# A change to a kernel

A Trainium2 kernel in Tile for eight cores. Each change is traced through the code before it is run; then its result is given, and at the end why.

## The inputs

From the reference program:

~~~python
D_MODEL = 1024
BATCH = 1
SEQ = 256
DEPTH = 1
HEAD_DIM = 64
A_HEADS = D_MODEL // (2 * HEAD_DIM)
A_KV_HEADS = 2
A_GROUP = A_HEADS // A_KV_HEADS
A_WIDTH = A_HEADS * HEAD_DIM
A_KV_WIDTH = A_KV_HEADS * HEAD_DIM
WINDOW = 128
B_HEADS = D_MODEL // (2 * HEAD_DIM)
B_WIDTH = B_HEADS * HEAD_DIM
MOBA_BLOCK = 256
MOBA_TOPK = 3
MOBA_CHUNK = 64
N_BUCKETS = 32
MAX_DISTANCE = 128
DN_ALPHA = (2.0 * DEPTH) ** 0.25
DN_BETA = (8.0 * DEPTH) ** -0.25
LN_EPS = 1e-5
NEG = -1e30
ATTN_SCALE = HEAD_DIM ** -0.5
IN_SIZES = (A_WIDTH, A_KV_WIDTH, A_KV_WIDTH, A_WIDTH,
            B_WIDTH, B_WIDTH, B_WIDTH, B_WIDTH,
            D_MODEL, D_MODEL)
IN_TOTAL = sum(IN_SIZES)
kernel_name = "hybrid_swa_sink_moba_gated_deepnorm"
_drawn_inputs = setup_float32
def setup_float32(seed: int = 0) -> dict:
    key = jax.random.key(0)
    ks = jax.random.split(key, 20)
    x = jax.random.normal(ks[0], (BATCH, SEQ, D_MODEL), jnp.float32)
    col_scale = (1.0, 1.0, DN_BETA, 1.0, 1.0, 1.0, DN_BETA, 1.0, 1.0, 1.0)
    blocks = [jax.random.normal(ks[1 + i], (DEPTH, D_MODEL, n), jnp.float32) * (D_MODEL ** -0.5 * s)
              for i, (n, s) in enumerate(zip(IN_SIZES, col_scale))]
    w_in = jnp.concatenate(blocks, axis=-1)
    b_gate = 0.1 * jax.random.normal(ks[11], (DEPTH, 2 * D_MODEL), jnp.float32)
    sinks = 0.5 * jax.random.normal(ks[12], (DEPTH, A_HEADS), jnp.float32)
    rel_table = 0.5 * jax.random.normal(ks[13], (N_BUCKETS, A_HEADS + B_HEADS), jnp.float32)
    w_out_a = jax.random.normal(ks[14], (DEPTH, A_WIDTH, D_MODEL), jnp.float32) * (A_WIDTH ** -0.5 * DN_BETA)
    w_out_b = jax.random.normal(ks[15], (DEPTH, B_WIDTH, D_MODEL), jnp.float32) * (B_WIDTH ** -0.5 * DN_BETA)
    w_out = jax.random.normal(ks[16], (DEPTH, D_MODEL, D_MODEL), jnp.float32) * (D_MODEL ** -0.5 * DN_BETA)
    ln_gamma = 1.0 + 0.01 * jax.random.normal(ks[17], (DEPTH, D_MODEL), jnp.float32)
    ln_beta = 0.01 * jax.random.normal(ks[18], (DEPTH, D_MODEL), jnp.float32)
    return {"x": x, "w_in": w_in, "b_gate": b_gate, "sinks": sinks, "rel_table": rel_table,
            "w_out_a": w_out_a, "w_out_b": w_out_b, "w_out": w_out,
            "ln_gamma": ln_gamma, "ln_beta": ln_beta}
def setup_float32(seed=0):
    import zlib
    import numpy as np
    out = dict(_drawn_inputs(seed))
    spreads = {}
    factors = {'b_gate': 8.0,
     'sinks': 8.0,
     'rel_table': 8.0,
     'w_out_a': 4.368,
     'w_out_b': 4.12,
     'w_out': 3.023,
     'ln_gamma': 5.739,
     'ln_beta': 5.802}
    for name, (base, spread) in spreads.items():
        noise = np.random.default_rng([zlib.crc32(name.encode()), seed]).standard_normal(out[name].shape)
        drawn = base * np.exp(spread * noise) if base else spread * noise
        out[name] = __import__('jax').numpy.asarray(drawn.astype(out[name].dtype))
    for name, factor in factors.items():
        out[name] = (out[name] * factor).astype(out[name].dtype)
    return out
def setup_inputs():
    return {k: jnp.asarray(v).astype(jnp.bfloat16) for k, v in setup_float32(0).items()}
~~~

## The kernel

This version passes the check below.

~~~python
import math
import numpy as np
import concourse.bass as bass
from concourse import mybir
BF = mybir.dt.bfloat16
F32 = mybir.dt.float32
ACT = mybir.ActivationFunctionType
ALU = mybir.AluOpType
AX = mybir.AxisListType
CORES = ("core_a", "core_b", "hbm")
QUAD = ("core_b", "hbm")
GROUPS = [list(range(8))]
NEG = -1e30
ALPHA = 2.0 ** 0.25
LN_EPS = 1e-5
UW = 385
C_SEL4, C_SELT, C_HOT = 0, 128, 192
def input_shard_spec():
    return {
        "rel_table": (None, CORES),
        "b_gate": (None, CORES),
        "sinks": (None, QUAD),
        "w_out_a": (None, None, QUAD),
        "w_out_b": (None, None, QUAD),
        "w_out": (None, QUAD, None),
    }
def _bucket(n):
    n = np.maximum(n, 0)
    nf = np.maximum(n, 1).astype(np.float32)
    large = 16 + (np.log(nf / np.float32(16)) / np.float32(math.log(8.0)) * np.float32(16)).astype(np.int32)
    large = np.minimum(large, 31)
    return np.where(n < 16, n, large)
def _constants():
    import ml_dtypes
    bf = np.zeros((128, C_HOT + 2 * UW), np.float32)
    for g in range(4):
        bf[g, C_SEL4 + 32 * g:C_SEL4 + 32 * g + 32] = 1.0
    p = np.arange(128)
    for t in range(2):
        for a in range(16):
            bf[p % 16 == a, C_SELT + 32 * t + 16 * t + a] = 1.0
    dist = 255 - np.arange(UW)
    b = _bucket(dist)
    for s in range(UW - 1):
        for h in range(2):
            if dist[s] >= 0:
                bf[b[s], C_HOT + h * UW + s] = 1.0
            if dist[s] < 0 or (h == 0 and dist[s] >= 128):
                bf[32, C_HOT + h * UW + s] = NEG
    bf[32, C_HOT + 2 * UW - 1] = NEG
    f = ((p[:, None] % 32) == (p[None, :] % 32)) / 1024.0
    return bf.astype(ml_dtypes.bfloat16), f.astype(np.float32)
def kernel(tc, ins, outs):
    nc = tc.nc
    x = ins["x"][0]
    w_in = ins["w_in"][0]
    out = outs[0][0]
    cbf_np, cf_np = _constants()
    cbf_d = nc.inline_tensor(cbf_np, name="cbf")
    cf_d = nc.inline_tensor(cf_np, name="cf32")
    with tc.sbuf_pool(name="sb", bufs=1) as sb, tc.psum_pool(name="ps", bufs=1) as psp, tc.manual_schedule():
        def T(shape, dtype, name):
            return sb.tile(shape, dtype, name=name)
        def P(bank, name, shape=(128, 512), dtype=F32):
            return psp.tile(list(shape), dtype, name=name, tag=f"bank{bank}")
        yall = T([128, 8, 256], BF, "yall")
        acc = T([128, 2, 1024], BF, "acc")
        fall = T([128, 8, 256], BF, "fall")
        HALF = [slice(0, 64), slice(64, 128)]
        CS = [slice(0, 512), slice(512, 1024)]
        PIECES = [(0, 0, 512), (0, 512, 512), (1, 0, 512), (1, 512, 256), (1, 768, 256)]
        GS = [slice(32 * g, 32 * g + 32) for g in range(4)]
        pid = nc.sync.partition_id()
        tab = T([33, 2], BF, "tab")
        xs = T([128, 2, 1024], BF, "xs")
        cbf = T([128, C_HOT], BF, "cbf_s")
        hot = T([33, 2 * UW], BF, "hot")
        sk = T([2, 1], BF, "sk")
        ident = T([128, 128], BF, "ident")
        anti = T([128, 128], BF, "anti")
        nc.scalar.dma_start(out=xs[:, 0, :], in_=x[0:128, :])
        nc.scalar.dma_start(out=hot[:], in_=cbf_d[0:33, C_HOT:])
        nc.scalar.dma_start(out=xs[:, 1, :], in_=x[128:256, :])
        nc.gpsimd.dma_start(out=tab[0:32, :], in_=ins["rel_table"][:, :])
        nc.gpsimd.dma_start(out=sk[:], in_=ins["sinks"].rearrange("o h -> h o"))
        sel4 = cbf[0:4, C_SEL4:C_SEL4 + 128]
        warm = T([128, 512], BF, "warm")
        onesq = T([128, 128], BF, "onesq")
        nc.gpsimd.memset(onesq[:], 1.0)
        nc.gpsimd.affine_select(ident[:], onesq[:], pattern=[[1, 128]], compare_op=ALU.is_equal, fill=0.0, base=0, channel_multiplier=-1)
        nc.gpsimd.affine_select(anti[:], onesq[:], pattern=[[1, 128]], compare_op=ALU.is_equal, fill=0.0, base=-127, channel_multiplier=1)
        nc.vector.memset(warm[:], 0.0)
        nc.vector.memset(tab[32:33, :], 1.0)
        head = T([2, 2, 128], BF, "head")
        nc.gpsimd.affine_select(head[:], onesq[0:2, 0:128].unsqueeze(1).to_broadcast([2, 2, 128]), pattern=[[1, 2], [0, 128]], compare_op=ALU.is_equal, fill=0.0, base=0, channel_multiplier=-1)
        warm2 = T([128, 1], F32, "warm2")
        nc.scalar.activation(warm2[:], warm[:, 0:1], ACT.Exp)
        wq = T([128, 8, 8, 64], BF, "wq")
        wsrc = w_in.rearrange("(k p) c -> p k c", p=128)
        bgall = T([1, 256], BF, "bgall")
        b2 = pid // 4
        b1 = (pid // 2) % 2
        b21 = (b2 + b1) // 2
        b20 = (b2 + pid % 2) // 2
        QA, QB, KA, KB, ZA, ZB, VA, VB = range(8)
        ALLK = slice(0, 8)
        def load(slot, start, ks=ALLK, n=1):
            nc.sync.dma_start(out=wq[:, ks, slot:slot + n, :].rearrange("p k s c -> p k (s c)"), in_=wsrc[:, ks, bass.ds(start, 64 * n)])
        kcol = 512 + 1280 * b2 + 64 * b1 + 192 * b21 + 128 * b20
        vcol = kcol + 128 + 384 * b2
        qcol = 128 * pid + 768 * b2
        load(QA, qcol, slice(0, 4), 2)
        load(QA, qcol, slice(4, 8), 2)
        load(KA, kcol, slice(0, 5))
        load(KB, kcol + 64 * b2, slice(0, 5))
        load(KA, kcol, slice(5, 8))
        load(KB, kcol + 64 * b2, slice(5, 8))
        w_ps = P(7, "w_ps")
        def keep_warm(n):
            for i in range(n):
                nc.tensor.matmul(w_ps[:], lhsT=warm[:, 0:128], rhs=warm[:], start=True, stop=True)
        pid_pe = nc.tensor.partition_id()
        keep_warm(3)
        xT = T([128, 8, 256], BF, "xT")
        XS = [slice(0, 5), slice(5, 8)]
        xps = [[P(2 * a + b, f"xp{a}{b}", (128, XS[b].stop - XS[b].start, 128), BF) for b in range(2)] for a in range(2)]
        def transposed_x(a):
            for b in range(2):
                for kk in range(XS[b].start, XS[b].stop):
                    nc.tensor.transpose(xps[a][b][:, kk - XS[b].start, :], xs[:, a, 128 * kk:128 * kk + 128], ident[:])
            ts = slice(128 * a, 128 * a + 128)
            nc.vector.tensor_copy(xT[:, XS[0], ts], xps[a][0][:])
            nc.scalar.copy(xT[:, XS[1], ts], xps[a][1][:])
        transposed_x(0)
        ub = T([2, UW], BF, "ub")
        hank = T([128, 2, 256], BF, "hank")
        up = P(4, "u_ps")
        nc.tensor.matmul(up[0:2, 0:UW], lhsT=tab[:], rhs=hot[:, bass.ds(pid_pe // 4 * UW, UW)], start=True, stop=True)
        nc.scalar.copy(ub[:], up[0:2, 0:UW])
        skm = T([2, 1], BF, "skm")
        zcol = 768 + 1536 * b2 + 128 * pid
        load(ZA, zcol, slice(0, 4), 2)
        for s in range(2):
            src = ub[s:s + 1, :]
            win = bass.AP(tensor=src.tensor, offset=src.offset, ap=[src.ap[0], [1, 128], [1, 256]])
            (nc.gpsimd if s == 0 else nc.sync).dma_start(out=hank[:, s, :], in_=win)
        nc.vector.tensor_tensor(skm[:], ub[:, UW - 1:UW], sk[:], ALU.add)
        load(ZA, zcol, slice(4, 8), 2)
        load(VA, vcol)
        load(VB, vcol + 64 * b2)
        nc.gpsimd.dma_start(out=bgall[:], in_=ins["b_gate"][:, :])
        wg = T([128, 8, 256], BF, "wg")
        for ks in (slice(0, 4), slice(4, 8)):
            nc.sync.dma_start(out=wg[:, ks, :], in_=wsrc[:, ks, bass.ds(3328 + 256 * pid, 256)])
        wo = T([128, 4, 256], BF, "wo")
        with tc.If(pid < 4) as cmp:
            nc.sync.dma_start(out=wo[:], in_=ins["w_out_a"][0].rearrange("(j p) c -> p j c", p=128))
        with cmp.Else():
            nc.sync.dma_start(out=wo[:], in_=ins["w_out_b"][0].rearrange("(j p) c -> p j c", p=128))
        wout = T([128, 2, 1024], BF, "wout")
        wos = ins["w_out"][0].rearrange("(b p) c -> p b c", p=128)
        nc.sync.dma_start(out=wout[:, :, CS[0]], in_=wos[:, :, CS[0]])
        transposed_x(1)
        with tc.collective(
            replica_groups=GROUPS,
            shared_outs=[yall[HALF[0]], yall[HALF[1]], *[acc[:, t, lo:lo + n] for t, lo, n in PIECES], *[fall[g] for g in GS]],
            sems=11,
        ) as cc:
            def proj(slot, name, bank):
                ps = P(bank, name)
                for k in range(8):
                    nc.tensor.matmul(ps[:, 0:256], lhsT=wq[:, k, slot:slot + 2, :].rearrange("p s c -> p (s c)"), rhs=xT[:, k, :], start=(k == 0), stop=(k == 7))
                return ps
            qT = T([128, 256], BF, "qT")
            kT = T([128, 256], BF, "kT")
            sps = [[P(4, "s_ps0", (128, 257)), P(5, "s_ps1", (128, 257))], [P(2, "r_ps0", (128, 129)), P(3, "r_ps1", (128, 129))]]
            SW = [[257, 257], [129, 129]]
            BN = [256, 128]
            def scores_bias(s, b):
                n = BN[b]
                nc.tensor.matmul(sps[b][s][:, 0:n], lhsT=anti[:], rhs=hank[:, s, 256 - n:256], start=False, stop=True)
            def scores_qk(s, b):
                hs, n = HALF[s], BN[b]
                qs = slice(128, 256) if b == 0 else slice(0, 128)
                nc.tensor.matmul(sps[b][s][:, 0:n], lhsT=qT[hs, qs], rhs=kT[hs, 0:n], start=True, stop=False)
            nm = [T([128, 2], F32, f"nm{s}") for s in range(2)]
            pr = [[T([128, SW[b][s]], BF, f"pr{b}{s}") for s in range(2)] for b in range(2)]
            sm = [T([128, 2], F32, f"sm{s}") for s in range(2)]
            def softmax_max(s, b):
                nc.vector.tensor_reduce(nm[s][:, b:b + 1], sps[b][s][:], axis=AX.X, op=ALU.max, negate=True)
            def softmax_exp(s, b):
                nc.scalar.activation(pr[b][s][:], sps[b][s][:], ACT.Exp, bias=nm[s][:, b:b + 1], scale=1.0, accum_out=sm[s][:, b:b + 1])
            dg = [T([128, 2, 128], BF, f"dg{s}") for s in range(2)]
            ri = [T([128, 2], F32, f"ri{s}") for s in range(2)]
            def softmax_diag(s, b):
                nc.vector.reciprocal(ri[s][:, b:b + 1], sm[s][:, b:b + 1])
                nc.vector.tensor_scalar(dg[s][:, b, :], ident[:], ri[s][:, b:b + 1], 0.5, ALU.mult, ALU.mult)
            q_ps = P(6, "q_ps")
            for t in range(2):
                for k in range(8):
                    nc.tensor.matmul(q_ps[:, 128 * t:128 * t + 128], lhsT=wq[:, k, QA:QB + 1, :].rearrange("p s c -> p (s c)"), rhs=xT[:, k, 128 * t:128 * t + 128], start=(k == 0), stop=(k == 7))
            nc.scalar.mul(qT[:], q_ps[:, 0:256], 0.125)
            for b in range(2):
                for s in range(2):
                    nc.tensor.matmul(sps[b][s][:, BN[b]:BN[b] + 1], lhsT=head[:, s, :], rhs=skm[:], start=True, stop=True)
            kps = [P(0, "k_ps0", (128, 128)), P(1, "k_ps1", (128, 128))]
            for k in range(8):
                for t in range(2):
                    nc.tensor.matmul(kps[t][:], lhsT=wq[:, k, KA:KB + 1, :].rearrange("p s c -> p (s c)"), rhs=xT[:, k, 128 * t:128 * t + 128], start=(k == 0), stop=(k == 7))
            nc.vector.tensor_copy(kT[:, 0:128], kps[0][:])
            nc.scalar.copy(kT[:, 128:256], kps[1][:])
            for b in range(2):
                for s in range(2):
                    scores_qk(s, b)
            for s in range(2):
                for b in range(2):
                    scores_bias(s, b)
            for s in range(2):
                for b in range(2):
                    softmax_max(s, b)
                    softmax_exp(s, b)
            z_ps = proj(ZA, "z_ps", 1)
            zt = T([128, 256], F32, "zt")
            tps = [P(2, "t_ps0"), P(3, "t_ps1")]
            vps = [P(6, "v_psa"), P(0, "v_psb")]
            yps = [P(4, "y_ps0"), P(5, "y_ps1")]
            pt = [T([128, 384], BF, f"pt{s}") for s in range(2)]
            V = T([128, 2, 2, 64], BF, "V")
            sz = T([128, 256], BF, "sz")
            yT = T([128, 256], BF, "yT")
            def transposed_p(s):
                nc.tensor.matmul(tps[s][:, 128:256], lhsT=pr[0][s][:, 0:128], rhs=dg[s][:, 0, :], start=True, stop=True)
                nc.tensor.matmul(tps[s][:, 256:384], lhsT=pr[0][s][:, 128:256], rhs=dg[s][:, 0, :], start=True, stop=True)
                nc.tensor.matmul(tps[s][:, 0:128], lhsT=pr[1][s][:, 0:128], rhs=dg[s][:, 1, :], start=True, stop=True)
            def values(s):
                for t in range(2):
                    for k in range(8):
                        nc.tensor.matmul(vps[s][:, 64 * t:64 * t + 64], lhsT=xT[:, k, 128 * t:128 * t + 128], rhs=wq[:, k, VA + s, :], start=(k == 0), stop=(k == 7))
            def copied_v(s):
                nc.vector.tensor_copy(V[:, s], vps[s][:, 0:128].rearrange("p (t c) -> p t c", t=2))
            def attended(s):
                hs = HALF[s]
                nc.tensor.matmul(yps[s][hs, 0:256], lhsT=V[:, s, 0, :], rhs=pt[s][:, 0:256], start=True, stop=False)
                nc.tensor.matmul(yps[s][hs, 128:256], lhsT=V[:, s, 1, :], rhs=pt[s][:, 256:384], start=False, stop=True)
            def sent(s):
                hs = HALF[s]
                nc.vector.tensor_tensor(yT[hs, :], yps[s][hs, 0:256], sz[hs, :], ALU.mult)
                inc = cc.remote_dma_broadcast_einops(yall[hs], yT[hs, :], remote_sem=cc.sems[s], repeat="R p f -> S p R f")
                cc.wait_inc(cc.sems[s], inc, acquire=[yall[hs]])
            for s in range(2):
                for b in range(2):
                    softmax_diag(s, b)
            nc.scalar.activation(zt[:], z_ps[:, 0:256], ACT.Tanh, scale=0.5)
            for s in range(2):
                values(s)
                transposed_p(s)
                nc.scalar.copy(pt[s][:], tps[s][:, 0:384])
            copied_v(0)
            nc.vector.scalar_tensor_tensor(sz[:], zt[:], 1.0, z_ps[:, 0:256], ALU.add, ALU.mult)
            copied_v(1)
            attended(0)
            sent(0)
            attended(1)
            sent(1)
            xr = T([32, 1024], BF, "xr")
            nc.vector.tensor_copy(wout[64:65, 0:1, 512:513], yT[64:65, 0:1])
            nc.sync.dma_start(out=wout[:, :, CS[1]], in_=wos[:, :, CS[1]])
            nc.sync.dma_start(out=xr[:], in_=x[bass.ds(pid * 32, 32), :])
            cf = T([128, 128], F32, "cf_s")
            gb = T([4, 2, 256], BF, "gb")
            nc.gpsimd.dma_start(out=gb[:, 0, :], in_=ins["ln_gamma"][0].rearrange("(g c) -> g c", g=4))
            nc.gpsimd.dma_start(out=gb[:, 1, :], in_=ins["ln_beta"][0].rearrange("(g c) -> g c", g=4))
            nc.gpsimd.dma_start(out=cbf[:], in_=cbf_d[:, 0:C_HOT])
            nc.gpsimd.dma_start(out=cf[:], in_=cf_d[:])
            gt = T([128, 2, 256], F32, "gt")
            gps = [P(1, "g_ps0"), P(6, "g_ps1")]
            hb_ps = P(2, "hb_ps")
            for j in range(2):
                nc.tensor.matmul(hb_ps[:, j:j + 1], lhsT=bgall[:, 128 * j:128 * j + 128], rhs=onesq[0:1, 0:1], start=True, stop=True)
            hb = T([128, 2], F32, "hb")
            nc.scalar.mul(hb[:], hb_ps[:, 0:2], 0.5)
            for j in range(2):
                for k in range(8):
                    nc.tensor.matmul(gps[j][:, 0:256], lhsT=wg[:, k, 128 * j:128 * j + 128], rhs=xT[:, k, :], start=(k == 0), stop=(k == 7))
                nc.scalar.activation(gt[:, j, :], gps[j][:, 0:256], ACT.Tanh, bias=hb[:, j:j + 1], scale=0.5)
            warm3 = T([128, 1], F32, "warm3")
            nc.scalar.activation(warm3[:], warm2[:], ACT.Sqrt)
            o_ps = [[P(2, "o00"), P(3, "o01")], [P(4, "o10"), P(5, "o11")]]
            mg = T([128, 2, 2, 128], BF, "mg")
            PB = {(0, 0): 0, (0, 512): 1, (0, 768): 7, (1, 0): 6, (1, 256): 4, (1, 512): 2, (1, 768): 3}
            def tile_of(ap, t):
                return ap.rearrange("p (s t a) -> p t s a", t=2, a=16)[:, t]
            def rows(ap):
                return ap.rearrange("p (s a) -> p s a", a=16)
            def projected(base):
                for t in range(2):
                    for cb in range(2):
                        for j in range(4):
                            nc.tensor.matmul(o_ps[t][cb][:, 0:128], lhsT=wo[:, j, 128 * cb:128 * cb + 128], rhs=tile_of(yall[:, base + j, :], t), start=(j == 0), stop=(j == 3))
            with tc.If(pid_pe < 4) as cmp:
                projected(0)
            with cmp.Else():
                projected(4)
            for t in range(2):
                for cb in range(2):
                    nc.vector.scalar_tensor_tensor(rows(mg[:, cb, t]), tile_of(gt[:, cb, :], t), 1.0, rows(o_ps[t][cb][:, 0:128]), ALU.add, ALU.mult)
            pb = T([128, 2, 1024], BF, "pb")
            kscale = 0.5 / ALPHA
            def partial(t, lo, n, evict):
                dst = P(PB[t, lo], f"p{t}_{lo}", (128, n))
                for cb in range(2):
                    nc.tensor.matmul(dst[:], lhsT=mg[:, cb, t], rhs=wout[:, cb, lo:lo + n], start=(cb == 0), stop=(cb == 1))
                if evict is nc.scalar:
                    nc.scalar.mul(pb[:, t, lo:lo + n], dst[:], kscale)
                else:
                    nc.vector.tensor_scalar(pb[:, t, lo:lo + n], dst[:], kscale, None, ALU.mult)
            partial(0, 0, 512, nc.scalar)
            partial(0, 512, 256, nc.vector)
            partial(0, 768, 256, nc.scalar)
            partial(1, 0, 256, nc.vector)
            partial(1, 256, 256, nc.scalar)
            partial(1, 512, 256, nc.vector)
            partial(1, 768, 256, nc.scalar)
            def exchanged(i):
                t, lo, n = PIECES[i]
                inc = cc.remote_dma_broadcast_einops(acc[:, t, lo:lo + n], pb[:, t, lo:lo + n], remote_sem=cc.sems[2 + i], rearrange="R (S a) c -> S (R a) c")
                cc.wait_inc(cc.sems[2 + i], inc, acquire=[acc[:, t, lo:lo + n]])
            for i in range(5):
                exchanged(i)
            gb_ps = P(0, "gb_ps")
            nc.tensor.matmul(gb_ps[:], lhsT=sel4, rhs=gb[:].rearrange("p a c -> p (a c)"), start=True, stop=True)
            gbb = T([128, 2, 256], BF, "gbb")
            nc.scalar.copy(gbb[:], gb_ps[:])
            fps = [P(4, "f_psa", (128, 256)), P(5, "f_psb", (128, 256))]
            for f_ps in fps:
                for g in range(4):
                    nc.tensor.matmul(f_ps[GS[g], :], lhsT=ident[0:32, 0:32], rhs=xr[:, 256 * g:256 * g + 256], start=True, stop=False, tile_position=(0, 32 * g))
            m_ps = P(3, "m_ps", (128, 1))
            e_ps = P(1, "e_ps", (128, 1))
            for t, lo, n in PIECES:
                for f_ps in fps:
                    for g in range(lo // 256, (lo + n) // 256):
                        nc.tensor.matmul(f_ps[GS[g], :], lhsT=cbf[:, C_SELT + 32 * t:C_SELT + 32 * t + 32], rhs=acc[:, t, 256 * g:256 * g + 256], start=False, stop=(t == 1), tile_position=(0, 32 * g))
            st = [T([128, 1], F32, "st0"), T([128, 1], F32, "st1")]
            sq = T([128, 256], F32, "sq")
            nc.scalar.activation(sq[:], fps[0][:], ACT.Square, accum_out=st[1][:])
            nc.vector.tensor_reduce(st[0][:], fps[1][:], axis=AX.X, op=ALU.add)
            nc.tensor.matmul(e_ps[:], lhsT=cf[:], rhs=st[1][:], start=True, stop=True)
            nc.tensor.matmul(m_ps[:], lhsT=cf[:], rhs=st[0][:], start=True, stop=True)
            e2 = T([128, 1], F32, "e2")
            nc.vector.tensor_scalar(e2[:], e_ps[:], LN_EPS / (ALPHA * ALPHA), None, ALU.add)
            nv = T([128, 1], F32, "nv")
            nc.vector.tensor_scalar(nv[:], m_ps[:], m_ps[:], e2[:], ALU.mult, ALU.subtract)
            sd = T([128, 1], F32, "sd")
            nc.scalar.activation(sd[:], nv[:], ACT.Sqrt, scale=-1.0)
            zc = T([128, 256], F32, "zc")
            nc.vector.scalar_tensor_tensor(zc[:], fps[1][:], m_ps[:], gbb[:, 0, :], ALU.subtract, ALU.mult)
            rs = T([128, 1], F32, "rs")
            nc.vector.reciprocal(rs[:], sd[:])
            fin = T([128, 256], BF, "fin")
            nc.vector.scalar_tensor_tensor(fin[:], zc[:], rs[:], gbb[:, 1, :], ALU.mult, ALU.add)
            od = out.rearrange("(r t) (g c) -> g t r c", t=32, g=4)
            for g in range(4):
                inc = cc.remote_dma_broadcast_einops(fall[GS[g]], fin[GS[g], :], remote_sem=cc.sems[7 + g], repeat="R p f -> S p R f")
                cc.wait_inc(cc.sems[7 + g], inc, acquire=[fall[GS[g]]])
            for g in range(4):
                nc.sync.dma_start(out=od[g], in_=fall[GS[g], :, :])
~~~

## The check

Each version is built for the chip and then run in the instruction-level simulator with its race detector on. The run must end, and the outputs must be finite and agree with the reference within bounds. A version can fail by a data race, a semaphore race, a deadlock, NaN or inf, wrong values, a read of memory that it has not written, or a refusal by the build. The simulator fills memory that was never written with NaN and refuses most reads of bytes that still belong to an earlier tile. Tile gives a tile its slot at its first write; tiles of one tag take their slots in the order in which the code first writes them, while other ready work may be reordered; a deadlock over slots is found when the kernel is built. The race detector takes semaphore waits and drains, with what follows from them, as order. Queue order serves between TensorE's matmuls and transposes, except in the row-tile case below; on another engine it does not order a compute instruction's write after an earlier compute instruction's read, whatever the distance. It also counts as data races, when nothing orders them, two engines on one PSUM bank and 32-partition quadrant, reads included; two matmuls from different row tiles of one tiling mode into one bank and quadrant; and two Pool instructions in which different Q7 cores both read or both write the same 16 partitions, the cores being counted from each operand's start partition. A wait on an engine's compute instruction covers its earlier compute instructions. Most reads of SBUF or PSUM bytes last written under another tensor's name are refused, padding included.

## Change 1, to the kernel above

~~~diff
--- before.py
+++ after.py
@@ -164,7 +164,7 @@
         with tc.collective(
             replica_groups=GROUPS,
             shared_outs=[yall[HALF[0]], yall[HALF[1]], *[acc[:, t, lo:lo + n] for t, lo, n in PIECES], *[fall[g] for g in GS]],
-            sems=11,
+            sems=10,
         ) as cc:
             def proj(slot, name, bank):
                 ps = P(bank, name)
@@ -247,6 +247,15 @@
                 nc.vector.tensor_tensor(yT[hs, :], yps[s][hs, 0:256], sz[hs, :], ALU.mult)
                 inc = cc.remote_dma_broadcast_einops(yall[hs], yT[hs, :], remote_sem=cc.sems[s], repeat="R p f -> S p R f")
                 cc.wait_inc(cc.sems[s], inc, acquire=[yall[hs]])
+            gt = T([128, 2, 256], F32, "gt")
+            gps = [P(1, "g_ps0"), P(6, "g_ps1")]
+            hb_ps = P(7, "hb_ps")
+            hb = T([128, 2], F32, "hb")
+            def gates(j, ks):
+                for k in ks:
+                    nc.tensor.matmul(gps[j][:, 0:256], lhsT=wg[:, k, 128 * j:128 * j + 128], rhs=xT[:, k, :], start=(k == 0), stop=(k == 7))
+            def opened(j):
+                nc.scalar.activation(gt[:, j, :], gps[j][:, 0:256], ACT.Tanh, bias=hb[:, j:j + 1], scale=0.5)
             for s in range(2):
                 for b in range(2):
                     softmax_diag(s, b)
@@ -260,6 +269,10 @@
             copied_v(1)
             attended(0)
             sent(0)
+            for j in range(2):
+                nc.tensor.matmul(hb_ps[:, j:j + 1], lhsT=bgall[:, 128 * j:128 * j + 128], rhs=onesq[0:1, 0:1], start=True, stop=True)
+            nc.scalar.mul(hb[:], hb_ps[:, 0:2], 0.5)
+            gates(0, range(0, 3))
             attended(1)
             sent(1)
             xr = T([32, 1024], BF, "xr")
@@ -272,17 +285,10 @@
             nc.gpsimd.dma_start(out=gb[:, 1, :], in_=ins["ln_beta"][0].rearrange("(g c) -> g c", g=4))
             nc.gpsimd.dma_start(out=cbf[:], in_=cbf_d[:, 0:C_HOT])
             nc.gpsimd.dma_start(out=cf[:], in_=cf_d[:])
-            gt = T([128, 2, 256], F32, "gt")
-            gps = [P(1, "g_ps0"), P(6, "g_ps1")]
-            hb_ps = P(2, "hb_ps")
-            for j in range(2):
-                nc.tensor.matmul(hb_ps[:, j:j + 1], lhsT=bgall[:, 128 * j:128 * j + 128], rhs=onesq[0:1, 0:1], start=True, stop=True)
-            hb = T([128, 2], F32, "hb")
-            nc.scalar.mul(hb[:], hb_ps[:, 0:2], 0.5)
-            for j in range(2):
-                for k in range(8):
-                    nc.tensor.matmul(gps[j][:, 0:256], lhsT=wg[:, k, 128 * j:128 * j + 128], rhs=xT[:, k, :], start=(k == 0), stop=(k == 7))
-                nc.scalar.activation(gt[:, j, :], gps[j][:, 0:256], ACT.Tanh, bias=hb[:, j:j + 1], scale=0.5)
+            gates(0, range(3, 8))
+            opened(0)
+            gates(1, range(8))
+            opened(1)
             warm3 = T([128, 1], F32, "warm3")
             nc.scalar.activation(warm3[:], warm2[:], ACT.Sqrt)
             o_ps = [[P(2, "o00"), P(3, "o01")], [P(4, "o10"), P(5, "o11")]]
@@ -323,10 +329,12 @@
             partial(1, 768, 256, nc.scalar)
             def exchanged(i):
                 t, lo, n = PIECES[i]
-                inc = cc.remote_dma_broadcast_einops(acc[:, t, lo:lo + n], pb[:, t, lo:lo + n], remote_sem=cc.sems[2 + i], rearrange="R (S a) c -> S (R a) c")
-                cc.wait_inc(cc.sems[2 + i], inc, acquire=[acc[:, t, lo:lo + n]])
-            for i in range(5):
-                exchanged(i)
+                return cc.remote_dma_broadcast_einops(acc[:, t, lo:lo + n], pb[:, t, lo:lo + n], remote_sem=cc.sems[max(1 + i, 2)], rearrange="R (S a) c -> S (R a) c")
+            inc = exchanged(0) + exchanged(1)
+            cc.wait_inc(cc.sems[2], inc, acquire=[acc[:, 0, c] for c in CS])
+            for i in range(2, 5):
+                t, lo, n = PIECES[i]
+                cc.wait_inc(cc.sems[1 + i], exchanged(i), acquire=[acc[:, t, lo:lo + n]])
             gb_ps = P(0, "gb_ps")
             nc.tensor.matmul(gb_ps[:], lhsT=sel4, rhs=gb[:].rearrange("p a c -> p (a c)"), start=True, stop=True)
             gbb = T([128, 2, 256], BF, "gbb")
@@ -358,10 +366,11 @@
             rs = T([128, 1], F32, "rs")
             nc.vector.reciprocal(rs[:], sd[:])
             fin = T([128, 256], BF, "fin")
-            nc.vector.scalar_tensor_tensor(fin[:], zc[:], rs[:], gbb[:, 1, :], ALU.mult, ALU.add)
+            nc.vector.scalar_tensor_tensor(fin[:, 0:176], zc[:, 0:176], rs[:], gbb[:, 1, 0:176], ALU.mult, ALU.add)
+            nc.gpsimd.scalar_tensor_tensor(fin[:, 176:256], zc[:, 176:256], rs[:], gbb[:, 1, 176:256], ALU.mult, ALU.add)
             od = out.rearrange("(r t) (g c) -> g t r c", t=32, g=4)
             for g in range(4):
-                inc = cc.remote_dma_broadcast_einops(fall[GS[g]], fin[GS[g], :], remote_sem=cc.sems[7 + g], repeat="R p f -> S p R f")
-                cc.wait_inc(cc.sems[7 + g], inc, acquire=[fall[GS[g]]])
+                inc = cc.remote_dma_broadcast_einops(fall[GS[g]], fin[GS[g], :], remote_sem=cc.sems[6 + g], repeat="R p f -> S p R f")
+                cc.wait_inc(cc.sems[6 + g], inc, acquire=[fall[GS[g]]])
             for g in range(4):
                 nc.sync.dma_start(out=od[g], in_=fall[GS[g], :, :])
~~~

### Trace

1. The diff, hunk by hunk.
 - `sems=11` becomes `sems=10`.
 - `gt`, `gps` (banks 1 and 6), `hb_ps` (bank 2 before, bank 7 now) and `hb` are named earlier, and helpers `gates` and `opened` appear.
 - After `sent(0)`: two `hb_ps` matmuls, the ScalarE `mul` into `hb`, and `gates(0, range(0, 3))` into bank 1.
 - The old gate block becomes `gates(0, range(3, 8))`, `opened(0)`, `gates(1, range(8))`, `opened(1)`.
 - `exchanged` returns its increment; pieces 0 and 1 share `cc.sems[2]` with one wait, and pieces 2 to 4 use sems 3 to 5.
 - `fin` is split: columns 0:176 on VectorE, 176:256 on GpSimd. The last four broadcasts use `cc.sems[6 + g]`.

2. Semaphore indices. `sent` uses sems 0 and 1. `max(1 + i, 2)` gives 2, 2, 3, 4, 5 for i = 0..4. The waits name `cc.sems[2]`, then `cc.sems[1 + i]` = 3, 4, 5 for i = 2, 3, 4. The final loop uses 6, 7, 8, 9 in both the send and the wait. The indices run from 0 to 9, which is ten, as `sems=10` says.

3. Can the shared `cc.sems[2]` wait be met by the wrong increments? `inc = exchanged(0) + exchanged(1)` issues both broadcasts, then waits once for the sum. The Trainium skill warns that two DMAs in flight on one semaphore can satisfy a wait for a partial count. Here there is no partial wait: the only wait asks for everything both pieces add, so it is met only when both have landed from every sender. Nothing later increments sem 2. The printed code has always passed the returned increment to `wait_inc` as the amount to wait for, and the sum is used the same way; how the builder represents it is not printed.

4. Does the joint wait acquire what was declared? `[acc[:, 0, c] for c in CS]` is columns 0:512 and 512:1024 of t = 0. `PIECES[0]` and `PIECES[1]` declare exactly those two ranges in `shared_outs`. For i = 2 the acquire is (1, 0, 512), for i = 3 (1, 512, 256), for i = 4 (1, 768, 256), each the declared one. In `cc.wait_inc(cc.sems[1 + i], exchanged(i), ...)` Python evaluates the send before the call, so each send precedes its wait. The five `acc` reads by `fps` matmuls follow all of these. Sending piece 1 before waiting for piece 0 removes a stall and adds none, so no new cycle among cores arises.

5. Bank 7 order. First writes under the tag: `w_ps` in `keep_warm(3)`, then `hb_ps`, then `p0_768` through `PB[(0, 768)] = 7`. `w_ps` is written only by TensorE and never read, so its release needs just its three matmuls, which are long past. `hb_ps` is read by `nc.scalar.mul(hb[:], hb_ps[:, 0:2], 0.5)` and by nothing later; `p0_768` waits for that read. Its two matmuls each start a group at columns 0 and 1. The second clears bits, not data, by the Trainium skill's PSUM page, and neither accumulates, so column 0 survives. Both use partition 0 of `bgall` and `onesq`, hence one row tile. The earlier 128-row matmuls are not another row tile of the same mode.

6. Who writes the operands of the early gate work? `bgall` is filled by a GpSimd DMA before the collective, `onesq` by the first memset, `wg` by the two sync DMAs of `ks` 0:4 and 4:8, and `xT` by `transposed_x`. `gates(0, range(0, 3))` reads k = 0, 1, 2, all in the first half of `wg`. These producers do not depend on `attended(1)`: the first later sync transfer tied to it, `wout[:, :, CS[1]]`, is behind the `wg` loads in its queue. No loop of waits forms.

7. Bank 1 order. First writes: `xp01`, `k_ps1`, `z_ps`, `g_ps0`, `e_ps` and `p0_512` in whichever place their first writes fall. `z_ps` is read by the ScalarE Tanh and by `scalar_tensor_tensor(sz...)` on VectorE. `g_ps0` must wait for the latter, which is written before `attended(0)`. That VectorE line needs `copied_v(0)` and `zt`, both fed by TensorE work already issued, so TensorE cannot be waiting on itself. `p0_512` is first written in `partial`, before `e_ps`, and both after `opened(0)` has read `g_ps0`.

8. Does splitting the accumulation lose a sum? k = 0 starts; k = 1 and 2 add; then `attended(1)` writes bank 5, partitions 64 to 127; then k = 3 to 7 add, with `stop` at 7. A start in bank 5 clears bits only in its own bank. No start falls in bank 1 in between. The sum holds all eight terms once. `g_ps1` is in bank 6, first written after `v_psa`, whose last read is `copied_v(0)`, already earlier. Its k runs 0 to 7 whole.

9. Bank 2 without `hb_ps`: `t_ps0` now is followed by `o00`. `o00` waits for the `pt[0]` copy that reads `t_ps0`. Removing the intermediate tile takes no wait that anyone else used, since `hb` is still produced before `opened(0)` reads `hb[:, 0:1]`.

10. ScalarE neighbours. The `hb` multiply sits after the two `pt` copies and before `opened(0)`. It waits for the `hb_ps` matmuls, which sit behind `attended(0)` on TensorE, which needs `pt[0]` from an earlier ScalarE copy. The chain runs forward only.

11. The GpSimd half of `fin`. Operands: `zc`, `rs`, `gbb` and `fin`, all made by `T`, so all SBUF; the rule that GpSimd cannot touch PSUM is kept. `m_ps` is used only in the VectorE line writing `zc`. The scalar `rs[:]` is [128, 1] F32. The widths are 80 on all three tensors. The Trainium skill does not say whether this opcode is among those Pool has; nothing printed rules it out.

12. Is there a race in the split? `zc` and `rs` come from VectorE and `gbb` from ScalarE, so GpSimd needs waits for them, which Tile derives from the tracked reads. The two writers cover bytes 0:352 and 352:512 of each `fin` row and do not overlap. All operands start at partition 0, so core k serves partitions 16k to 16k+15, and no earlier Pool compute shares these bytes across cores. The broadcasts read `fin[GS[g], :]`, columns 0 to 255, so they depend on both writers. The shared port between the two engines costs time only.

13. Values: both halves compute `zc * rs + gbb[:, 1]` with matching column slices, 0:176 and 176:256, covering 256 columns. Nothing is left unwritten.

14. Weighing. No index, bank, byte range or wait is left unmatched. The riskiest new accesses are the shared `cc.sems[2]`, closed by the single wait on the full sum with both slices acquired, and the GpSimd `scalar_tensor_tensor`, whose operands are all SBUF tiles. What remains is the build's acceptance of that Pool instruction and of one semaphore for two broadcasts. The forecast is that the version passes.

Verdict before the run: it passes the check (chance of passing: 85 in 100).

### Result

The version was refused by the build.

~~~text
ValueError: I-523: Engine Pool is invalid for TensorScalarPtr instruction. Must be DVE. A scalar_tensor_tensor runs only on the Vector engine (DVE), and the compiler refuses the program. Use nc.vector.scalar_tensor_tensor
~~~

## Trying a fix

I-523 says that a scalar_tensor_tensor, built as a TensorScalarPtr instruction, runs only on the Vector engine and that Pool is invalid for it. Change 1 cut the write of `fin` in two: columns 0:176 stay on `nc.vector`, while columns 176:256 go to `nc.gpsimd.scalar_tensor_tensor`. Step 11 checked the memories and widths of its operands and left the opcode open. The build refuses that line whatever its operands are. A repair can supply the 80 columns from an engine that has the instruction. Moving the line to `nc.vector` keeps its product and sum, its slices and the rest of the change. Composing it from other Pool instructions would rest on further opcodes that are not shown to be accepted. The other three printed uses of scalar_tensor_tensor, for `sz`, `mg` and `zc`, are already on `nc.vector`.

~~~diff
--- before.py
+++ after.py
@@ -368,5 +368,5 @@
             fin = T([128, 256], BF, "fin")
             nc.vector.scalar_tensor_tensor(fin[:, 0:176], zc[:, 0:176], rs[:], gbb[:, 1, 0:176], ALU.mult, ALU.add)
-            nc.gpsimd.scalar_tensor_tensor(fin[:, 176:256], zc[:, 176:256], rs[:], gbb[:, 1, 176:256], ALU.mult, ALU.add)
+            nc.vector.scalar_tensor_tensor(fin[:, 176:256], zc[:, 176:256], rs[:], gbb[:, 1, 176:256], ALU.mult, ALU.add)
             od = out.rearrange("(r t) (g c) -> g t r c", t=32, g=4)
             for g in range(4):
~~~

Both parts of `fin` now use the instruction on the engine that has it, with disjoint columns and SBUF operands from partition 0, so no new hazard between them is expected. The refusal came at build time and may have hidden a fault in the joint wait on `cc.sems[2]` or in the early gate matmuls. Both announced sums and the bank 1 and 7 orders hold on recount, so a pass is likely. Chance of passing: 88 in 100.

The patched version passed the check.

The patch cures the fault: the patched version, which was not run on a chip, holds no Pool instruction of the refused kind. It gives up the sharing of `fin` between two engines, so VectorE writes both parts in turn. One `nc.vector` line over all 256 columns would do as well. The shared `cc.sems[2]` and the early gate matmuls passed with it, but no run tested either alone.

## Why change 1 failed

The rule that decides the case comes from the message: a `scalar_tensor_tensor` may be issued only on the Vector engine, wherever its operands lie and whatever their widths. Before the change a single `nc.vector` line wrote all of `fin`, and the kernel's other uses of the operation were on `nc.vector` too, so the rule was met throughout.

On a chip. The build refuses this version, so no program exists and nothing reaches a chip.

The trace in hindsight. Step 11 went wrong. It reached the deciding line and asked whether Pool has this opcode, then closed the question with "nothing printed rules it out". That took silence for permission, and step 14 carried the doubt into a forecast of a pass.

The printed code gave a warning, though not the rule: in the kernel before the change, `nc.gpsimd` is named only for `memset`, `affine_select` and DMAs.

Step 3 is too loose on waiting: `cc.wait_inc` holds no engine by default, and later accesses to the acquired buffers wait. So step 4's claim that the change "removes a stall" is false; the earlier wait between the two sends stalled nothing. Step 4's "five `acc` reads" are five passes of the loop over `PIECES`, which hold sixteen matmuls that read `acc`.

Step 11 is also false in saying that `m_ps` is used only in the line writing `zc`: the VectorE line writing `nv` reads it too, though no GpSimd line does.

To carry over. When a change moves a computation from VectorE to GpSimd, check that the exact instruction is allowed on Pool, beyond checking that its operands are in SBUF; `scalar_tensor_tensor` is allowed only on the Vector engine.
